# A change to a kernel

A Trainium2 kernel in raw Bass. Each change is traced through the code before it is run; then its result is given, and at the end why.

## The inputs

From the reference program:

~~~python
D_MODEL = 1024
BATCH = 1
SEQ = 128
DEPTH = 1
DEC_BATCH = 1
DEC_SEQ = 256
PAST_LEN = 128
GRID_W = 64
D_CONV = D_MODEL
D_RNN = D_MODEL
N_RNN_HEADS = 8
RNN_HEAD_DIM = D_RNN // N_RNN_HEADS
CONV_MIX_W = 3
CONV_MIX_LEFT = 1
RNN_CONV_W = 4
RNN_CONV_LEFT = 2
RG_C = 8.0
N_GROUPS = 4
EXPERTS_PER_GROUP = 8
N_EXPERTS = N_GROUPS * EXPERTS_PER_GROUP
TOP_K = 2
D_EXPERT = 512
EPS = 1e-6
D_IN = 3 * D_CONV + 2 * D_RNN + 2 * D_MODEL
IN_SPLITS = (D_CONV, 2 * D_CONV, 3 * D_CONV, 3 * D_CONV + D_RNN, 3 * D_CONV + 2 * D_RNN,
             3 * D_CONV + 2 * D_RNN + D_MODEL)
F32 = jnp.float32
kernel_name = 'hybrid_conv_rglru_hmoe_diffusion_step'
~~~

The reference program's inputs, by name, type and shape:

~~~text
x_prompt: float32 [1, 128, 1024]
x_sample: float32 [1, 256, 1024]
state_rnn: float32 [1, 1, 2, 1024]
c: float32 [1, 1024]
c_ctx: float32 [1024]
w_ada: float32 [1, 1024, 6144]
b_ada: float32 [1, 6144]
g_norm1: float32 [1, 1024]
g_norm2: float32 [1, 1024]
w_in: float32 [1, 1024, 7168]
conv_w: float32 [1, 3, 1024]
w_conv_out: float32 [1, 1024, 1024]
rnn_conv_w: float32 [1, 4, 1024]
rnn_conv_b: float32 [1, 1024]
w_gate_a: float32 [1, 2, 8, 128, 128]
b_gate_a: float32 [1, 2, 1024]
w_gate_x: float32 [1, 2, 8, 128, 128]
b_gate_x: float32 [1, 2, 1024]
lam: float32 [1, 2, 1024]
w_rnn_out: float32 [1, 1024, 1024]
w_o: float32 [1, 1024, 1024]
w_router_group: float32 [1, 1024, 4]
b_router_group: float32 [1, 4]
w_router_expert: float32 [1, 1024, 32]
b_router_expert: float32 [1, 32]
w1: float32 [1, 32, 1024, 512]
w3: float32 [1, 32, 1024, 512]
w2: float32 [1, 32, 512, 1024]
g_final: float32 [1024]
~~~

## The kernel

This version passes the check below. Parts that the changes do not touch are left out, as marked.

~~~python
from contextlib import ExitStack
import concourse.bass as bass
from concourse import mybir
F32 = mybir.dt.float32
F32R = mybir.dt.float32r
U32 = mybir.dt.uint32
I32 = mybir.dt.int32
ALU = mybir.AluOpType
ACT = mybir.ActivationFunctionType
AX_X = mybir.AxisListType.X
P = 128
EPS = 1e-6
RG_C = 8.0
GRID_W = 64
def layer_program(nc, x_prompt, x_sample, state_rnn, c, c_ctx, w_ada, b_ada, g_norm1, g_norm2, w_in,
# ... lines 16 to 18 left out
    D = w_o.shape[1]
    NP_TOK = x_prompt.shape[1]
    NS_TOK = x_sample.shape[1]
    T = NP_TOK + NS_TOK
    TT = T // P
    KD = D // P
    NG = w_router_group.shape[2]
    NE = w_router_expert.shape[2]
    EG = NE // NG
    FE = w1.shape[3]
    JF = FE // P
    assert NP_TOK == P and D == 1024 and FE == 512 and NS_TOK % GRID_W == 0
    CW = 512
# ... lines 32 to 34 left out
    LAP = 8
    SUBS = 3
    QUART = KD * CW // 4
    BANKS = 8
# ... lines 39 to 42 left out
    CG = 1 + NP_TOK + 1 + ROWS * (GRID_W + 1)
    CAP = 64
    OB = 4
    OC = (T - CAP) // OB
    OT = OB * OC
# ... lines 48 to 51 left out
    CVW, RCW, RCB, BGA, BGX, LAM, NPAR = 96, 120, 152, 160, 176, 192, 208
    NPA = 96
# ... lines 54 to 65 left out
    U_COL = {"b": 0, "c": D, "v": 2 * D, "xr": 3 * D, "g": 4 * D, "ma": 5 * D, "mb": 6 * D}
    stream, chunks = [], []
    def add_chunk(kind, half):
        chunks.append((kind, half))
        for m in range(CT):
            stream.append((kind, CT * half + m))
    def add_gates(b):
        for h in (2 * b, 2 * b + 1):
            for d in range(2):
# ... lines 75 to 82 stand in the diff
    START = [("par", 0), ("par", 1), ("adaR", 0), ("xT", 0), ("xT", 1), ("xT", 2), ("xT", 3), ("adaR", 1),
             ("adaC", 0), ("xT", 4), ("xT", 5), ("xT", 6), ("xT", 7), ("adaR", 2), ("adaC", 1),
             ("adaC", 2), ("adaR", 3), ("adaC", 3)]
    stream += START
# ... lines 87 to 110 left out
    N_OF = {s: n for n, s in enumerate(stream)}
# ... lines 112 to 117 left out
    with ExitStack() as ctx:
        def sb(name, shape, dt=F32):
            return ctx.enter_context(nc.sbuf_tensor(name, shape, dt))
        def sem(name):
            return ctx.enter_context(nc.semaphore(name))
        CHUNK = 4 * KD * CW
        HALF = P // 2
        assert CAP == HALF
        TROWS = 80
# ... lines 127 to 141 left out
        cp = over("cp", "cp", [P, 2 * 4 * CG])
        h_hl = over("h_hl", "ra", [P, 2, KD, T], F32R)
        mod_sb = over("mod_sb", "gw", [P, 3, 2, D])
        x_T = over("x_T", "ra", [P, KD, HALF])
# ... lines 146 to 154 left out
        slot6 = over("slot6", "lru", [P, KD * CW], offset=4 * KD * T)
        slot7 = over("slot7", "lru", [P, KD * CW], offset=4 * KD * T + CHUNK)
        row_junk = over("row_junk", "lru", [P, D], offset=4 * KD * T + 2 * CHUNK)
        assert 4 * KD * T + 2 * CHUNK + 4 * D <= sizes["lru"] + sizes["sub"]
        oh = sb("oh", [P, 2 * TT * 2 * NE + TT * NE + TT * 2 * 2 * CAP])
        pT = sb("pT", [P, NPAR])
        ident = sb("ident", [P, P])
        ones = sb("ones", [P, P])
        before = sb("before", [P, P])
# ... lines 164 to 169 stand in the diff
        A1 = sb("A1", [P, KD, 2])
        sp = sb("sp", [P, 6, 16])
        rate = sb("rate", [P, 2, 16])
        stc = sb("stc", [P, 16])
        stat = sb("stat", [P, 3, 3, TT])
# ... lines 175 to 178 left out
        rt = sb("rt", [P, TT, 64])
        rti = sb("rti", [P, TT, 16], U32)
        rank = sb("rank", [P, TT, 2])
# ... lines 182 to 187 left out
        weight_col = sb("weight_col", [CAP, 4])
        idx = [sb(f"idx{s}", [CAP, 1], U32) for s in range(2)]
# ... lines 190 to 192 left out
        bank = [ctx.enter_context(nc.psum_tensor(f"bank{i}", [P, 512], F32)) for i in range(BANKS)]
        x_in_rows = xcy[:, 0:TT * D].rearrange("p (t d) -> p t d", t=TT)
        oh_u = oh[:, :].bitcast(U32)
        n_oh = TT * 2 * NE
        pick = oh[:, 0:n_oh].rearrange("p (t k e) -> p t k e", t=TT, k=2)
        tok_oh = oh[:, n_oh:2 * n_oh].rearrange("p (t k e) -> p t k e", t=TT, k=2)
# ... lines 199 to 204 stand in the diff
        G1, A2, B2 = mod_sb[:, 0], mod_sb[:, 1], mod_sb[:, 2]
        x_rows = hg[:, :].rearrange("p (t d) -> p t d", t=TT)
        xc = xcy[:, :].rearrange("p (k t) -> p k t", k=KD)
# ... lines 208 to 213 left out
        xs = lru[:, 0:TT * D].rearrange("p (t d) -> p t d", t=TT)
        junk = lru[:, TT * D:TT * D + D]
        SA = lru[:, 0:KD * T].rearrange("p (k t) -> p k t", k=KD)
# ... lines 217 to 220 left out
        gfin = cp[:, 2 * D:3 * D]
# ... lines 222 to 232 left out
        h2 = xcy[:, 0:2 * D].rearrange("p (b d) -> p b d", b=2)
        x1T = xcy[:, 2 * D:3 * D].rearrange("p (k t) -> p k t", k=KD)
# ... lines 235 to 259 left out
        tile_done = sem("tile_done")
        bank_free = [sem(f"bank_free{s}") for s in range(BANKS)]
# ... lines 262 to 294 left out
        mod_out = sem("modulation_out")
        mod_in = [sem(f"modulation_in{v}") for v in range(4)]
        gfin_in = sem("g_final_in")
# ... lines 298 to 303 stand in the diff
        both_ready = sem("both_ready")
        wr_ready = sem("router_times_gain")
        places_ready = sem("places_ready")
        step_p = sem("gpsimd_step")
        onehots_ready = sem("onehots_ready")
# ... lines 309 to 315 left out
        idx_ready = sem("idx_ready")
        gathers_begun = sem("gathers_begun")
        xg_in = [sem(f"xg_in{s}") for s in range(2)]
        xg_used = sem("xg_transposed")
        xT_a = sem("x_blocks_by_scalar")
        xT_v = sem("x_blocks_by_vector")
# ... lines 322 to 362 left out
        def wait_tile(eng, name):
            eng.wait_ge(tile_done, N_OF[name] + 1)
        def wait_read(eng, name):
            n = N_OF[name]
            eng.wait_ge(bank_free[n % BANKS], n // BANKS + 1)
# ... lines 368 to 398 left out
                wait_tile(eng, ("wo", TT - 1, chunks[n][1]))
# ... lines 400 to 417 left out
        def wait_weights(eng, i, s, w):
            n = moe_slot(s, w)
            before_moe = N1 // SLOTS if n in IN_RING else 0
            eng.wait_ge(moe_landed[n], 16 * (i * (3 * LAP // MSLOTS) + (3 * s + w) // MSLOTS + 1 + before_moe))
        @block.sync
        def _(eng):
# ... lines 424 to 451 left out
            wait_tile(eng, ("yb", KD - 1))
            eng.wait_ge(mod_out, 16)
            def load_mod(v, dst):
                eng.dma_start(dst, mod_rows_v[:, v, :].partition_broadcast(P)).then_inc(mod_in[v], 16)
# ... lines 456 to 475 left out
            load(1, 1, 2)
            wait_chunk_used(eng, N1 - SLOTS + 3)
            load(2, 2, 0)
# ... lines 479 to 484 stand in the diff
                multiplied_in(e - 3)
                load(e, s, 0)
                multiplied_out(e - 3)
# ... lines 488 to 490 left out
            for s in range(3, LAP):
                load_expert(s, s)
            with eng.Fori(1, NE // LAP) as i:
                for s in range(LAP):
                    load_expert(i * LAP + s, s)
# ... lines 496 to 512 left out
        def _(eng):
            eng.memset(ident[:, :], 0.0).then_inc(consts, 1)
            eng.memset(ones[:, :], 1.0).then_inc(consts, 1)
# ... lines 516 to 518 left out
            eng.affine_select(out=before[:, :], in_=ones[:, :], compare_op=ALU.is_gt, fill=0.0,
                              base=0, pattern=[[1, P]], channel_multiplier=-1).then_inc(consts, 1)
            eng.iota(iota[:, :], pattern=[[1, T]], base=0, channel_multiplier=0,
                     allow_small_or_imprecise_dtypes=True).then_inc(consts, 1)
            eng.iota(tok[:, :, :], pattern=[[0, 2], [P, TT]], base=-UNUSED, channel_multiplier=1,
# ... lines 524 to 530 stand in the diff
                                       bounds_check=T - 1, oob_is_err=False).then_inc(xg_in[s], 16)
            def token_column(e, s):
                eng.tensor_copy(token_col[:, s:s + 1], slot_token[:, bass.ds(e, 1)]).then_inc(token_cols, 1)
# ... lines 534 to 536 left out
                write_lo(eng, q, lo_p)
            steps = [0]
            def then(ins):
# ... lines 540 to 578 stand in the diff
                    weight_column(i * 4 + s, s)
            eng.wait_ge(added, 6 * (NE - 1))
            for b in range(2, 4):
                eng.wait_ge(gated, 6 * (NE - 1) + b + 1)
                rows = x_rows[:, b // 2, (b % 2) * CW:(b % 2 + 1) * CW]
                eng.tensor_tensor(rows, rows, last_gated[:, b - 2, :], ALU.add).then_inc(added_last, 1)
            eng.wait_ge(flag_ready, 1)
            most = eng.value_load(flag[0:1, 0:1], min_val=0, max_val=T)
            with eng.If(most > CAP):
# ... lines 588 to 610 left out
        def _(eng):
            def open_tile(name):
                n = N_OF[name]
                if n >= BANKS:
                    eng.wait_ge(bank_free[n % BANKS], n // BANKS)
                return bank[n % BANKS]
            def transpose_params(j):
                rows = (NPA, NPAR - NPA)[j]
                ps = open_tile(("par", j))
                eng.wait_ge(params_in[j], 16 * (7 if j == 0 else 6))
                eng.transpose(ps[:, 0:rows], par_rows[0:rows, j, :], ident[0:rows, 0:rows])\
                    .then_inc(tile_done, 1)
            def transpose_x(k):
                ps = open_tile(("xT", k))
                eng.wait_ge(xs_ready, TT)
                for t in range(TT):
                    mm = eng.transpose(ps[:, t * P:(t + 1) * P], xs[:, t, k * P:(k + 1) * P], ident[:, :])
                mm.then_inc(tile_done, 1)
            def ada_rows(j):
# ... lines 630 to 633 left out
                for k in range(KD):
                    g = 32 * (k % 4)
                    mm = eng.matmul(ps[g:g + 32, :], cvec[:, k, :], slot_k(n)[:, k, :], start=(k < 4), stop=(k >= 4))
                mm.then_inc(tile_done, 1)
            def ada_columns(j):
                ps = open_tile(("adaC", j))
                rows = arow[:, j, :] if j < 4 else arow_late
                eng.wait_ge(selectors, 1)
                wait_read(eng, ("adaR", j))
                for m in range(CT):
                    mm = eng.matmul(ps[:, 2 * m:2 * m + 2], rows[:, m * P:(m + 1) * P], selc[:, :],
                                    start=True, stop=True)
                mm.then_inc(tile_done, 1)
# ... lines 647 to 653 left out
            def router_constants():
# ... lines 655 to 658 left out
                for cnd in range(2):
                    for k in range(KD):
                        mm = eng.matmul(ps[:, 64 * cnd:64 * cnd + NG + NE], mod2[:, cnd, 1, k:k + 1].to_broadcast([P, P]),
                                        wr[:, k, :], start=(k == 0), stop=(k == KD - 1))
                mm.then_inc(tile_done, 1)
            def first_project(kind, x):
# ... lines 665 to 673 left out
                for m in range(SUBS):
                    wait_split(eng, m)
                    for k in range(KD):
                        mm = eng.matmul(tiles[m][:, 0:T], pairs[m][:, 1, k, :], x[:, 0, k, :],
# ... lines 678 to 680 left out
            def project(kind, half, x, ms=range(CT), ready=None):
                for m in ms:
                    ps = open_tile((kind, CT * half + m))
                    q = quarter_of(kind, CT * half + m)
                    _, pair = quarter(q)
                    wait_split(eng, q)
                    for k in range(KD):
# ... lines 688 to 691 left out
                        mm = eng.matmul(ps[:, 0:T], pair[:, 0, k, :], x[:, 0, k, :],
                                        start=False, stop=(k == KD - 1))
                    mm.then_inc(tile_done, 1)
            def gates(b):
                for h in (2 * b, 2 * b + 1):
                    eng.wait_ge(xc_ready, h + 1)
                    for d in range(2):
                        for x in range(2):
                            ps = open_tile(("gate", h, d, x))
                            eng.matmul(ps[:, 0:TG], gw[:, x, d, h, :], xc[:, h, :],
                                       start=True, stop=True).then_inc(tile_done, 1)
# ... lines 703 to 730 left out
            eng.transpose(ps[0:16, 0:P], stc[:, :], ident[:, :]).then_inc(tile_done, 1)
            def out_rows(t, half, between=()):
                ps = open_tile(("wo", t, half))
                n = C_OF[("wo", half)]
                wait_chunk(eng, n)
                for k in range(KD):
                    if t == 0 and half == 0:
                        eng.wait_ge(merged_ready, k + 1)
                    if k == KD // 2:
                        for name in between:
                            tile_work[name[0]](*name[1:])
                    mm = eng.matmul(ps[:, :], SA[:, k, t * P:(t + 1) * P], slot_k(n)[:, k, :],
                                    start=(k == 0), stop=(k == KD - 1))
                mm.then_inc(tile_done, 1)
            def transpose_x1(t, half):
                ps = open_tile(("x1T", t, half))
                eng.wait_ge(x1_ready, 2 * t + half + 1)
                for m in range(4):
                    k = 4 * half + m
                    mm = eng.transpose(ps[:, m * P:(m + 1) * P], x_rows[:, t, k * P:(k + 1) * P], ident[:, :])
                mm.then_inc(tile_done, 1)
            def route(t):
                ps = open_tile(("route", t))
                eng.wait_ge(wr_ready, 2)
                for k in range(KD):
                    if k % 4 == 0:
                        wait_read(eng, ("x1T", t, k // 4))
# ... lines 758 to 763 stand in the diff
                for u in range(t):
                    eng.matmul(ps[:, 0:NE], ones[:, :], both[:, u, :], start=(u == 0), stop=False)
                eng.matmul(ps[:, 0:NE], before[:, :], both[:, t, :], start=(t == 0), stop=True)\
                    .then_inc(tile_done, 1)
            def count_tokens():
                ps = open_tile(("count",))
                for t in range(TT):
# ... lines 771 to 796 stand in the diff
                for k in range(KD):
                    b, m = k // 4, k % 4
                    mm = eng.transpose(bank[b][:, m * P:m * P + TROWS], rows[0:TROWS, k, :], ident[0:TROWS, 0:TROWS])
                mm.then_inc(xg_used, 1)
            def sum_weights():
                eng.wait_ge(weights_ready, TT)
                for t in range(TT):
                    for k in range(2):
                        mm = eng.matmul(bank[7][0:CAP, 0:NE], rank_oh[:, t, k, 0, :], pick[:, t, k, :],
                                        start=(t == 0 and k == 0), stop=(t == TT - 1 and k == 1))
                mm.then_inc(weights_done, 1)
            def spread(i, s, e, bs):
                eng.wait_ge(y_lo_done, e + 1)
                eng.wait_ge(onehot_ready, e + 1)
                for b in bs:
# ... lines 812 to 814 left out
                    elif b == 2:
                        eng.wait_ge(slot_weights, 1)
                    eng.matmul(bank[SPREAD[b % 3]][:, :], token_oh[s % 2][:, t * P:(t + 1) * P], y_hl[:, half, :],
# ... lines 818 to 825 stand in the diff
                w1_k, w3_k = (moe_slots[moe_slot(s, w)].rearrange("p (k n) -> p k n", k=KD) for w in range(2))
                ps = bank[2]
# ... lines 828 to 833 stand in the diff
            def z_times(i, s, e, first):
                eng.wait_ge(zT_in, e + 1)
                if not first:
# ... lines 837 to 839 left out
                ps = bank[4]
                for j in range(JF):
                    eng.matmul(ps[0:HALF, :], zT_buf[:, j * HALF:(j + 1) * HALF], w[:, j, 0:CW],
                               start=(j == 0), stop=(j == JF - 1))
                    mm = eng.matmul(ps[HALF:P, :], zT_buf[:, j * HALF:(j + 1) * HALF], w[:, j, CW:D],
                                    start=(j == 0), stop=(j == JF - 1))
                mm.then_inc(y_done, 1)
            def transpose_z(e):
                eng.wait_ge(z_ready, e + 1)
                rows = z_rows.rearrange("t (j p) -> t j p", j=JF)
                for j in range(JF):
                    mm = eng.transpose(bank[6][:, j * P:j * P + TROWS], rows[0:TROWS, j, :], ident[0:TROWS, 0:TROWS])
                mm.then_inc(zT_done, 1)
            def expert(i, s, last=False):
                e = i * LAP + s
                first = isinstance(i, int) and i == 0 and s == 0
                def spread_before(bs):
                    if not first:
# ... lines 858 to 872 stand in the diff
                for s in range(LAP):
                    expert(i, s)
            for s in range(LAP):
                expert(NE // LAP - 1, s, last=(s == LAP - 1))
            spread(NE // LAP - 1, LAP - 1, NE - 1, range(6))
            eng.wait_ge(flag_ready, 1)
            most = eng.value_load(flag[0:1, 0:1], min_val=0, max_val=T)
            with eng.If(most > CAP):
                eng.wait_ge(added, 6 * NE - 2)
                eng.wait_ge(added_last, 2)
                for b in range(OB):
                    for t in range(TT):
                        for k in range(2):
                            eng.wait_ge(o_onehot, (b * TT + t) * 2 + k + 1)
                            mm = eng.matmul(bank[0][0:OC, b * NE:(b + 1) * NE],
                                            orank[:, b * OC:(b + 1) * OC], tok_oh[:, t, k, :],
                                            start=(t == 0 and k == 0), stop=(t == TT - 1 and k == 1))
                            mm.then_inc(o_table, 1)
                eng.wait_ge(o_list, 1)
                with eng.Fori(0, NE) as e:
                    eng.wait_ge(o_xg_in, e * (16 * OB) + 16 * OB)
                    for b in range(OB):
                        rows = oxg[0:OC, b, :].rearrange("t (p k) -> t k p", k=KD)
                        eng.wait_ge(o_xgT, e * (2 * OB) + 2 * b + 1)
                        for k in range(KD):
                            mm = eng.transpose(bank[k // 4][:, (k % 4) * OC:(k % 4 + 1) * OC],
                                               rows[:, k, :], ident[0:OC, 0:OC])
                        mm.then_inc(o_trans, 1)
# ... lines 901 to 903 left out
                    for j in range(JF):
                        eng.wait_ge(o_z, e * JF + j + 1)
                        for m in range(2):
                            w = ring[:, m, :].rearrange("p (k n) -> p k n", k=KD)
                            for k in range(KD):
                                mm = eng.matmul(bank[2 + m][:, 0:OT], w[:, k, j * P:(j + 1) * P],
                                                oxgT[:, k, :], start=(k == 0), stop=(k == KD - 1))
                            mm.then_inc(o_prod, 1)
# ... lines 912 to 914 left out
                    for b in range(OB):
                        eng.wait_ge(o_y, e * (2 * OB) + 2 * b + 1)
                        for half in range(2):
                            for j in range(JF):
                                mm = eng.matmul(bank[4 + half][0:OC, :], oz[:, j, b * OC:(b + 1) * OC],
                                                w[:, j, half * 512:(half + 1) * 512],
                                                start=(j == 0), stop=(j == JF - 1))
                        mm.then_inc(o_down, 1)
        @block.scalar
        def _(eng):
            steps = [0]
            def then(ins):
                ins.then_inc(step_a, 1)
                steps[0] += 1
                eng.wait_ge(step_a, steps[0])
            def tile(name):
                n = N_OF[name]
                eng.wait_ge(tile_done, n + 1)
                return bank[n % BANKS], bank_free[n % BANKS]
            fed = [0]
            def feed(last_q):
                while fed[0] <= min(last_q, NQ - 1):
# ... lines 937 to 941 left out
                    eng.activation(pair[:, 0], src, ACT.Copy).then_inc(hi_ready, 1)
# ... lines 943 to 1095 left out
            for kind, dst in (("ma", SA), ("mb", SB)):
                for k in range(KD):
# ... lines 1098 to 1102 left out
                    if kind == "mb":
                        eng.wait_ge(hg_ready, KD)
                        eng.activation(hs_hl[:, 0, k, :], hs[:, k, :], ACT.Copy).then_inc(act_hi, 1)
# ... lines 1106 to 1108 left out
            for k in range(KD):
                feed_behind("yb", k)
                if k == CT - 1:
                    ps, free = tile(("modT",))
                    eng.activation(mod_rows, ps[0:2 * 4 * KD, 0:P], ACT.Copy).then_inc(free, 1)
                    wait_read(eng, ("modT",))
                    eng.dma_start(mod_dram[:, :], mod_rows).then_inc(mod_out, 16)
                if k == 2:
                    for kk in range(KD):
                        wait_read(eng, ("b", kk))
                        eng.activation(h_hl[:, 0, kk, :], ya_in[:, kk, :], ACT.Copy).then_inc(act_hi, 1)
# ... lines 1120 to 1126 stand in the diff
            eng.dma_start(state_new[0, 0].rearrange("d (k p) -> (d k) p", p=P), st_sb)\
                .then_inc(state_out, 16)
            def x1_copy(t, half):
                ps, free = tile(("x1T", t, half))
                if half == 0 and t >= 1:
                    wait_tile(eng, ("route", t - 1))
                eng.activation(x1T[:, 4 * half:4 * half + 4, :].rearrange("p k t -> p (k t)"),
                               ps[:, :], ACT.Copy).then_inc(free, 1)
            def square(t):
                eng.wait_ge(x1_ready, 2 * t + 2)
                eng.activation(row_junk[:, :], x_rows[:, t, :], ACT.Square, accum_out=stat[:, 1, 0, t:t + 1])\
# ... lines 1138 to 1142 left out
            def store(t):
                eng.wait_ge(h2_ready, t + 1)
                eng.dma_start(h2_dram[t * P:(t + 1) * P, :], h2[:, t % 2, :]).then_inc(h2_out[t], 16)
            def top_exps(t):
                eng.wait_ge(tops_ready, t + 1)
                eng.activation(rt[:, t, 0:NG], lg[:, t, 0:NG], ACT.Exp, bias=rt[:, t, 32:33],
                               accum_out=rt[:, t, 33:34])
                eng.activation(rt[:, t, 34:35], rt[:, t, 35:36], ACT.Exp).then_inc(texp_ready, 1)
# ... lines 1151 to 1153 left out
            x1_copy(0, 1)
            square(1)
            root(1)
# ... lines 1157 to 1172 stand in the diff
                eng.wait_ge(zT_done, e + 1)
                eng.activation(zT_buf[:, :].rearrange("p (j t) -> p j t", j=JF),
                               bank[6][:, :].rearrange("p (j t) -> p j t", j=JF)[:, :, 0:HALF], ACT.Copy)\
                    .then_inc(zT_in, 1)
            def y_hi(i, s, e):
# ... lines 1178 to 1180 left out
                for half in range(2):
                    rows = slice(half * HALF, (half + 1) * HALF)
                    eng.activation(y_hl[rows, half, :], bank[4][rows, :], ACT.Copy).then_inc(y_hi_done, 1)
            def expert(i, s, last=False):
                e = i * LAP + s
                eng.wait_ge(h13_done, e + 1)
                if not (isinstance(i, int) and i == 0 and s == 0):
                    eng.wait_ge(z_ready, e)
                eng.activation(sil, bank[2][HALF:P, :], ACT.Silu).then_inc(silu_done, 1)
                if not last:
# ... lines 1191 to 1197 stand in the diff
                for s in range(LAP):
                    expert(i, s)
            for s in range(LAP):
                expert(NE // LAP - 1, s, last=(s == LAP - 1))
            eng.wait_ge(flag_ready, 1)
            most = eng.value_load(flag[0:1, 0:1], min_val=0, max_val=T)
            with eng.If(most > CAP):
                with eng.Fori(0, NE) as e:
                    for b in range(OB):
                        eng.wait_ge(o_trans, e * OB + b + 1)
                        eng.activation(oxgT[:, 0:4, b * OC:(b + 1) * OC],
                                       bank[0][:, 0:4 * OC].rearrange("p (k t) -> p k t", k=4),
                                       ACT.Copy).then_inc(o_xgT, 1)
                    for j in range(JF):
                        eng.wait_ge(o_prod, e * (2 * JF) + 2 * j + 1)
                        eng.wait_ge(o_z, e * JF + j + 1)
                        eng.activation(osil, bank[2][:, 0:OT], ACT.Silu).then_inc(o_silu, 1)
                    for b in range(OB):
                        eng.wait_ge(o_down, e * OB + b + 1)
                        eng.activation(oy[0:OC, 0:512], bank[4][0:OC, :], ACT.Copy).then_inc(o_y, 1)
# ... lines 1218 to 1237 left out
        def _(eng):
            steps = [0]
            def then(ins):
                ins.then_inc(step_v, 1)
                steps[0] += 1
                eng.wait_ge(step_v, steps[0])
            def tile(name):
                n = N_OF[name]
                eng.wait_ge(tile_done, n + 1)
                return bank[n % BANKS], bank_free[n % BANKS]
            eng.memset(cvec[:, :, :], 0.0).then_inc(cvec_zero, 1)
# ... lines 1249 to 1255 left out
            def mean_square(norm, sl):
                eng.tensor_scalar(stat[:, norm, 1, sl], stat[:, norm, 0, sl], 1.0 / D, EPS,
                                  ALU.mult, ALU.add).then_inc(mean_ready, 1)
# ... lines 1259 to 1271 left out
            def ada_columns(j):
                ps, free = tile(("adaC", j))
                bias = pT[:, BADA + CT * j:BADA + CT * (j + 1)]
                for cnd in range(2):
# ... lines 1276 to 1279 left out
                    last = eng.tensor_tensor(
# ... lines 1281 to 1293 left out
            for cnd in range(2):
                last = eng.scalar_tensor_tensor(out=A1[:, :, cnd], in0=mod[:, KD:2 * KD, cnd], scalar=1.0,
# ... lines 1296 to 1301 left out
            for k in range(KD + 1):
                if k < KD:
                    wait_read(eng, ("xT", k))
                    for cnd, (a, b) in enumerate(((0, NP_TOK), (NP_TOK, T))):
                        last = eng.tensor_scalar(xTr[:, k, a:b], xTr[:, k, a:b], A1[:, k, cnd:cnd + 1],
# ... lines 1307 to 1458 left out
            def router_constants():
                ps, free = tile(("rc",))
                eng.wait_ge(bias_in, 32)
                for cnd in range(2):
                    last = eng.tensor_tensor(rc[:, cnd, :], ps[:, 64 * cnd:64 * cnd + NG + NE], br[:, :], ALU.add)
                last.then_inc(free, 1)
# ... lines 1465 to 1467 left out
                ps, free = tile(("yb", k))
# ... lines 1469 to 1473 left out
            for k in range(KD):
# ... lines 1475 to 1478 left out
                wait_read(eng, ("yb", k))
                eng.tensor_tensor(SA[:, k, :], SA[:, k, :], SB[:, k, :], ALU.add).then_inc(merged_ready, 1)
            def residual(t, half):
                cnd = 0 if t == 0 else 1
                cols = slice(half * CW, (half + 1) * CW)
                ps, free = tile(("wo", t, half))
                if half or t:
                    eng.wait_ge(x1_ready, 2 * t + half)
                eng.tensor_tensor(wo_tmp, ps[:, :], G1[:, cnd, cols], ALU.mult).then_inc(free, 1)
                eng.wait_ge(free, N_OF[("wo", t, half)] // BANKS + 1)
                eng.tensor_tensor(x_rows[:, t, cols], x_rows[:, t, cols], wo_tmp, ALU.add).then_inc(x1_ready, 1)
            def mean(t):
                eng.wait_ge(ssq_ready, TT + t + 1)
                mean_square(1, slice(t, t + 1))
            def over_root(t):
                eng.wait_ge(rms_ready, t + 2)
# ... lines 1495 to 1506 stand in the diff
                ps, free = tile(("route", t))
                wait_read(eng, ("rc",))
                eng.scalar_tensor_tensor(out=lg[:, t, 0:NG], in0=ps[:, 0:NG], scalar=stat[:, 1, 0, t:t + 1],
                                         in1=rc[:, cnd, 0:NG], op0=ALU.mult, op1=ALU.add)
                eng.scalar_tensor_tensor(out=le[:, t, :], in0=ps[:, NG:NG + NE], scalar=stat[:, 1, 0, t:t + 1],
                                         in1=rc[:, cnd, NG:], op0=ALU.mult, op1=ALU.add).then_inc(free, 1)
                wait_read(eng, ("route", t))
# ... lines 1514 to 1516 left out
                then(eng.tensor_scalar(r[:, 40:40 + NG], iota[:, 0:NG], r[:, 36:37], -3.0e38, ALU.not_equal, ALU.mult))
# ... lines 1518 to 1523 left out
                for k in range(2):
                    last = eng.tensor_scalar(pick[:, t, k, :], iota[:, 0:NE], r[:, 46 + k:47 + k], None,
# ... lines 1526 to 1532 left out
            def weights(t):
                r = rt[:, t, :]
                eng.wait_ge(texp_ready, t + 1)
                then(eng.tensor_scalar(r[:, 48:49], r[:, 34:35], 1.0, None, ALU.add))
                then(eng.tensor_tensor(r[:, 49:50], r[:, 48:49], r[:, 33:34], ALU.mult))
                then(eng.reciprocal(wts[:, t, 0:1], r[:, 49:50]))
                then(eng.tensor_tensor(wts[:, t, 1:2], wts[:, t, 0:1], r[:, 34:35], ALU.mult))
                for k in range(2):
                    last = eng.tensor_scalar(pick[:, t, k, :], pick[:, t, k, :], wts[:, t, k:k + 1], None, ALU.mult)
# ... lines 1542 to 1557 stand in the diff
            eng.wait_ge(x_again, 32)
            eng.wait_ge(consts, 6)
            residual(0, 0)
# ... lines 1561 to 1575 stand in the diff
            mean(2)
            over_root(2)
            choose(2)
            norm2(2)
            place(2)
            ps, free = tile(("count",))
            eng.reduce_max(cmax[:, :], ps[:, 0:NE], AX_X).then_inc(free, 1)
            wait_read(eng, ("count",))
            eng.tensor_copy(flag[:, :], cmax[:, :]).then_inc(flag_ready, 1)
            ps, free = tile(("list",))
# ... lines 1586 to 1592 stand in the diff
                eng.wait_ge(token_cols, e + 1)
                if not (isinstance(e, int) and e < 2):
                    eng.wait_ge(spread_done, e * 6 - 6)
                eng.tensor_scalar(token_oh[s % 2][:, :], iota[:, :], token_col[:, s % 4:s % 4 + 1], None, ALU.is_equal)\
                    .then_inc(onehot_ready, 1)
            def y_lo(e):
                for half in range(2):
                    rows, others = (slice(h * HALF, (h + 1) * HALF) for h in (half, 1 - half))
                    eng.wait_ge(y_hi_done, e * 2 + half + 1)
                    last = eng.tensor_tensor(y_hl[others, half, :], bank[4][rows, :], y_hl[rows, half, :].bitcast(F32),
                                             ALU.subtract)
                last.then_inc(y_lo_done, 1)
            def add_spread(i, s, e, bs):
                def gate(b):
# ... lines 1607 to 1610 left out
                    eng.tensor_tensor(y_gated[:, b % 3, :], bank[SPREAD[b % 3]][:, :],
                                      G2[:, 0 if t == 0 else 1, half * CW:(half + 1) * CW], ALU.mult).then_inc(gated, 1)
                def add(b):
# ... lines 1614 to 1617 left out
                    rows = x_rows[:, t, half * CW:(half + 1) * CW]
                    eng.tensor_tensor(rows, rows, y_gated[:, b % 3, :], ALU.add).then_inc(added, 1)
# ... lines 1620 to 1623 left out
            def expert(i, s, last=False):
                e = i * LAP + s
                first = isinstance(i, int) and i == 0 and s == 0
# ... lines 1627 to 1630 left out
                if not first:
                    eng.wait_ge(zT_done, e)
                eng.scalar_tensor_tensor(out=z, in0=bank[2][0:HALF, :].rearrange("t (p j) -> t p j", j=JF),
# ... lines 1634 to 1636 left out
                if not last:
                    rows_copy(e + 1)
                if not first:
                    add_spread(i if s else i - 1, (s - 1) % LAP, e - 1, range(3, 6))
                token_onehot(e, s)
                y_lo(e)
            rows_copy(0)
            for t in range(TT):
                weights(t)
            eng.wait_ge(weights_done, 1)
            eng.tensor_copy(slot_weight[:, :], bank[7][0:CAP, 0:NE]).then_inc(slot_weights, 1)
            eng.wait_ge(mod_in[3], 16)
            for s in range(LAP):
                expert(0, s)
            with eng.Fori(1, NE // LAP - 1) as i:
                for s in range(LAP):
                    expert(i, s)
            for s in range(LAP):
                expert(NE // LAP - 1, s, last=(s == LAP - 1))
            def gate_last(b):
# ... lines 1657 to 1661 left out
                eng.tensor_tensor(dst, bank[SPREAD[b % 3]][:, :],
                                  G2[:, 0 if t == 0 else 1, half * CW:(half + 1) * CW], ALU.mult).then_inc(gated, 1)
            def add_last(b):
# ... lines 1665 to 1668 left out
                rows = x_rows[:, t, half * CW:(half + 1) * CW]
                eng.tensor_tensor(rows, rows, part, ALU.add).then_inc(added, 1)
# ... lines 1671 to 1680 left out
            eng.wait_ge(gfin_in, 16)
            def add_experts(t, w, done, then):
# ... lines 1683 to 1686 left out
                eng.tensor_tensor(x_rows[:, t, :], x_rows[:, t, :], y0, ALU.add).then_inc(done, 1)
            eng.wait_ge(flag_ready, 1)
            most = eng.value_load(flag[0:1, 0:1], min_val=0, max_val=T)
            with eng.If(most > CAP):
# ... lines 1691 to 1702 left out
                eng.tensor_scalar(olist_f, bank[0][0:OC, 0:OB * NE], float(UNUSED), None, ALU.add).then_inc(o_list, 1)
# ... lines 1704 to 1708 left out
                with eng.Fori(0, NE) as e:
# ... lines 1710 to 1714 left out
                    for j in range(JF):
                        eng.wait_ge(o_silu, e * JF + j + 1)
                        eng.wait_ge(o_prod, e * (2 * JF) + 2 * j + 2)
                        eng.tensor_tensor(oz[:, j, :], bank[3][:, 0:OT], osil, ALU.mult).then_inc(o_z, 1)
# ... lines 1719 to 1777 left out
~~~

## The check

Each version is built for the chip and then run in the instruction-level simulator with its race detector on. The run must end, and the outputs must be finite and agree with the reference within bounds. A version can fail by a data race, a semaphore race, a deadlock, NaN or inf, wrong values, a read of memory that it has not written, or a refusal by the build. The simulator fills memory that was never written with NaN and refuses most reads of bytes that still belong to an earlier tile.

## Change 1, to the kernel above

~~~diff
--- before.py
+++ after.py
@@ -75,8 +75,8 @@
                 for x in range(2):
                     stream.append(("gate", h, d, x))
     WO_ON = [("wo", 0, 0), ("wo", 0, 1), ("x1T", 0, 0), ("x1T", 0, 1), ("wo", 1, 0), ("route", 0), ("wo", 1, 1),
-             ("wo", 2, 0), ("x1T", 1, 0), ("x1T", 1, 1), ("rank", 0), ("route", 1), ("x1T", 2, 0), ("wo", 2, 1),
-             ("rank", 1), ("x1T", 2, 1), ("route", 2), ("rank", 2), ("count",), ("list",)]
+             ("rank", 0), ("x1T", 1, 0), ("x1T", 1, 1), ("wo", 2, 0), ("route", 1), ("x1T", 2, 0), ("wo", 2, 1),
+             ("rank", 1), ("x1T", 2, 1), ("route", 2), ("rank", 2), ("count",), ("x0",), ("list",)]
     assert TT == 3
     W_IN = [("xr", 0), 0, ("xr", 1), ("c", 0), 1, ("v", 0), ("b", 0), 2, ("g", 0), ("c", 1), 3, ("v", 1),
             ("b", 1), ("g", 1), ("ma", 0), ("ma", 1), ("mb", 0), ("mb", 1)]
@@ -164,6 +164,7 @@
         iota = sb("iota", [P, T])
         tok = sb("tok", [P, 2, TT])
         cvec = sb("cvec", [P, KD, 32])
+        assert TT * CAP <= 32 * KD
         selc = sb("selc", [P, 2])
         mod = sb("mod", [P, 2 * KD, 2])
         mod2 = sb("mod2", [P, 2, 4, KD])
@@ -199,6 +200,8 @@
         both = oh[:, 2 * n_oh:2 * n_oh + TT * NE].rearrange("p (t e) -> p t e", t=TT)
         rank_oh = oh[:, 2 * n_oh + TT * NE:2 * n_oh + TT * NE + TT * 2 * 2 * CAP]\
             .rearrange("p (t k c r) -> p t k c r", t=TT, k=2, c=2)
+        sel = cvec[:, :, :].rearrange("p k n -> p (k n)")[:, 0:TT * CAP].rearrange("p (t c) -> p t c", t=TT)
+        x1_gained = cp[:, 2 * D:3 * D]
         rc = pT[:, 0:2 * (NG + NE)].rearrange("p (c e) -> p c e", c=2)
         xTr = hg[:, :].rearrange("p (k t) -> p k t", k=KD)
         gw = gate_w[:, :].rearrange("p (x d h j) -> p x d h j", x=2, d=2, h=KD)
@@ -298,6 +301,9 @@
         state_out = sem("state_out")
         x1_ready = sem("x1_ready")
         h2_ready = sem("h2_ready")
+        x1_gain = sem("x1_times_gain")
+        sel_ready = sem("first_expert_onehots")
+        x0_used = sem("first_rows_used")
         h2_out = [sem(f"h2_out{t}") for t in range(TT)]
         tops_ready = sem("tops_ready")
         texp_ready = sem("top_exps_ready")
@@ -479,6 +485,7 @@
             eng.wait_ge(h2_ready, TT)
             load(2, 2, 1)
             load_mod(3, G2)
+            eng.dma_start(gfin, g_final.partition_broadcast(P)).then_inc(gfin_in, 16)
             multiplied_in(0)
             load(2, 2, 2)
             def load_expert(e, s):
@@ -524,7 +531,7 @@
                      allow_small_or_imprecise_dtypes=True).then_inc(consts, 1)
             def gather(e, s):
                 eng.tensor_copy(idx[s][:, :], lists[:, bass.ds(e, 1)]).then_inc(idx_ready, 1)
-                eng.wait_ge(idx_ready, e + 1)
+                eng.wait_ge(idx_ready, e)
                 eng.sem_inc(gathers_begun, 1)
                 eng.indirect_dma_start(out=xg[0:CAP, s, :], out_offset=None, in_=h2_dram[:, :],
                                        in_offset=bass.IndirectOffsetOnAxis(ap=idx[s][:, 0:1], axis=0),
@@ -540,39 +547,49 @@
                 ins.then_inc(step_p, 1)
                 steps[0] += 1
                 eng.wait_ge(step_p, steps[0])
-            def places(t):
-                r = rt[:, t, :]
+            def times_gain(t, half):
+                cols = slice(half * CW, (half + 1) * CW)
+                eng.wait_ge(x1_ready, 2 * t + half + 1)
+                if t:
+                    eng.wait_ge(h2_ready, t)
+                eng.tensor_tensor(x1_gained[:, cols], x_rows[:, t, cols], A2[:, 0 if t == 0 else 1, cols],
+                                  ALU.mult).then_inc(x1_gain, 1)
+            def token_rows(t):
                 eng.wait_ge(both_ready, t + 1)
-                then(eng.tensor_scalar(r[:, 52:54], r[:, 46:48], float(NE // 2), 2.0, ALU.is_lt, ALU.mult))
-                eng.tensor_scalar(r[:, 50:52], r[:, 46:48], float(NE // 2), float(CAP - 1), ALU.is_ge, ALU.mult)
-                then(eng.tensor_scalar(r[:, 52:54], r[:, 52:54], -1.0, None, ALU.add))
-                for k in range(2):
-                    eng.tensor_scalar(rank_oh[:, t, k, :, :], iota[:, 0:CAP].unsqueeze(1).to_broadcast([P, 2, CAP]),
-                                      r[:, 52 + k:53 + k], r[:, 50 + k:51 + k], ALU.mult, ALU.add)
                 for k in range(2):
                     last = eng.tensor_scalar(tok_oh[:, t, k, :], pick[:, t, k, :], tok[:, k, t:t + 1], None,
                                              ALU.mult)
                 last.then_inc(places_ready, 1)
-            for t in range(TT):
-                places(t)
+            wait_read(eng, ("yb", KD - 1))
+            eng.wait_ge(mod_in[2], 16)
+            times_gain(0, 0)
+            times_gain(0, 1)
+            times_gain(1, 0)
+            token_rows(0)
+            times_gain(1, 1)
+            times_gain(2, 0)
+            token_rows(1)
+            times_gain(2, 1)
+            token_rows(2)
             wait_read(eng, ("list",))
             eng.wait_ge(flag_ready, 1)
             for t in range(TT):
                 eng.wait_ge(h2_out[t], 16)
-            for e in range(2):
-                gather(e, e)
-                token_column(e, e)
+            token_column(0, 0)
+            gather(1, 1)
+            token_column(1, 1)
             eng.wait_ge(slot_weights, 1)
             for e in range(2):
                 weight_column(e, e)
             for e in range(2, 4):
-                eng.wait_ge(xg_used, e - 1)
+                if e >= 3:
+                    eng.wait_ge(xg_used, e - 2)
                 gather(e, e % 2)
                 token_column(e, e)
                 weight_column(e, e)
             with eng.Fori(1, NE // 4) as i:
                 for s in range(4):
-                    eng.wait_ge(xg_used, i * 4 + (s - 1))
+                    eng.wait_ge(xg_used, i * 4 + (s - 2))
                     gather(i * 4 + s, s % 2)
                     eng.wait_ge(z_ready, i * 4 + (s - 3))
                     token_column(i * 4 + s, s)
@@ -758,6 +775,18 @@
                     mm = eng.matmul(ps[:, 0:NG + NE], x1T[:, k, :], wr_gain[:, 0 if t == 0 else 1, k, :],
                                     start=(k == 0), stop=(k == KD - 1))
                 mm.then_inc(tile_done, 1)
+            def first_rows(t, ks=range(KD)):
+                ps = bank[N_OF[("x0",)] % BANKS]
+                if t == 0 and ks[0] == 0:
+                    open_tile(("x0",))
+                rows = h2[:, t % 2, :].rearrange("t (p k) -> t k p", k=KD)
+                eng.wait_ge(sel_ready, t + 1)
+                eng.wait_ge(h2_ready, t + 1)
+                for k in ks:
+                    mm = eng.matmul(ps[:, k * HALF:(k + 1) * HALF], rows[:, k, :], sel[:, t, :],
+                                    start=(t == 0 and k == 0), stop=(t == TT - 1 and k == KD - 1))
+                if ks[-1] == KD - 1:
+                    mm.then_inc(tile_done if t == TT - 1 else x0_used, 1)
             def rank_tokens(t):
                 ps = open_tile(("rank", t))
                 eng.wait_ge(both_ready, t + 1)
@@ -771,26 +800,45 @@
                     mm = eng.matmul(ps[:, 0:NE], ones[:, :], both[:, t, :], start=(t == 0),
                                     stop=(t == TT - 1))
                 mm.then_inc(tile_done, 1)
-            def list_tokens():
-                ps = open_tile(("list",))
-                eng.wait_ge(onehots_ready, TT)
-                for t in range(TT):
+            def list_tokens(ts):
+                ps = bank[N_OF[("list",)] % BANKS]
+                if ts[0] == 0:
+                    open_tile(("list",))
+                eng.wait_ge(onehots_ready, ts[-1] + 1)
+                eng.wait_ge(places_ready, ts[-1] + 1)
+                for t in ts:
                     for k in range(2):
                         mm = eng.matmul(ps[:, 0:NE], rank_oh[:, t, k, :, :].rearrange("p c r -> p (c r)"), tok_oh[:, t, k, :],
                                         start=(t == 0 and k == 0), stop=(t == TT - 1 and k == 1))
-                mm.then_inc(tile_done, 1)
-            tile_work = {"wo": out_rows, "x1T": transpose_x1, "route": route, "rank": rank_tokens,
-                         "count": count_tokens, "list": list_tokens}
-            between = {("wo", 1, 0): [("x1T", 0, 0), ("x1T", 0, 1)], ("wo", 2, 1): [("x1T", 2, 0)]}
-            inside = [name for names in between.values() for name in names]
-            for name in WO_ON:
-                if name in between:
-                    out_rows(*name[1:], between[name])
-                elif name not in inside:
-                    tile_work[name[0]](*name[1:])
-            for b in range(BANKS):
-                uses = (len(stream) - b + BANKS - 1) // BANKS
-                eng.wait_ge(bank_free[b], uses)
+                if ts[-1] == TT - 1:
+                    mm.then_inc(tile_done, 1)
+            def out_with_transposes(t, half, *blocks):
+                out_rows(t, half, [("x1T", *b) for b in blocks])
+            tile_work = {"x1T": transpose_x1}
+            out_rows(0, 0)
+            out_rows(0, 1)
+            out_with_transposes(1, 0, (0, 0), (0, 1))
+            route(0)
+            out_rows(1, 1)
+            rank_tokens(0)
+            out_with_transposes(2, 0, (1, 0), (1, 1))
+            route(1)
+            out_with_transposes(2, 1, (2, 0))
+            rank_tokens(1)
+            first_rows(0, range(0, 4))
+            transpose_x1(2, 1)
+            route(2)
+            first_rows(0, range(4, KD))
+            first_rows(1)
+            list_tokens(range(0, 2))
+            rank_tokens(2)
+            count_tokens()
+            first_rows(2)
+            list_tokens(range(2, 3))
+            def banks_read(which):
+                for b in which:
+                    uses = (len(stream) - b + BANKS - 1) // BANKS
+                    eng.wait_ge(bank_free[b], uses)
             def transpose_rows(e, s, land):
                 eng.wait_ge(xg_in[s], land)
                 rows = xg[:, s, :].rearrange("t (p k) -> t k p", k=KD)
@@ -818,8 +866,8 @@
                                start=True, stop=True).then_inc(spread_done, 1)
             def hidden(i, s, e, first, between):
                 eng.wait_ge(xT_a, e + 1)
-                eng.wait_ge(xT_v, e + 1)
                 if not first:
+                    eng.wait_ge(xT_v, e)
                     eng.wait_ge(z_ready, e)
                 wait_weights(eng, i, s, 0)
                 wait_weights(eng, i, s, 1)
@@ -828,6 +876,8 @@
                 for k in range(KD):
                     if k == 3:
                         between()
+                    if first and k == 4:
+                        banks_read((N_OF[("x0",)] % BANKS,))
                     eng.matmul(ps[HALF:P, :], x_T[:, k, :], w1_k[:, k, :], start=(k == 0), stop=(k == KD - 1))
                     mm = eng.matmul(ps[0:HALF, :], x_T[:, k, :], w3_k[:, k, :], start=(k == 0), stop=(k == KD - 1))
                 mm.then_inc(h13_done, 1)
@@ -858,15 +908,14 @@
                         spread(i if s else i - 1, (s - 1) % LAP, e - 1, bs)
                 hidden(i, s, e, first, lambda: spread_before(range(3)))
                 if first:
+                    banks_read(range(BANKS))
                     sum_weights()
                 if not last:
-                    transpose_rows(e + 1, 1 - s % 2, 16 * (i * (LAP // 2) + (s + 1) // 2 + 1))
+                    transpose_rows(e + 1, 1 - s % 2, 16 * (i * (LAP // 2) + (s + 1) // 2 + (1 - s % 2)))
                 spread_before(range(3, 6))
                 transpose_z(e)
                 z_times(i, s, e, first)
-            for _ in range(4):
-                eng.matmul(bank[7][:, 0:T], ones[:, :], iota[:, :], start=True, stop=True)
-            transpose_rows(0, 0, 16)
+            banks_read((2,))
             for s in range(LAP):
                 expert(0, s)
             with eng.Fori(1, NE // LAP - 1) as i:
@@ -1120,7 +1169,6 @@
             follow("ya", 0)
             follow("ya", 1)
             wait_tile(eng, ("yb", KD - 1))
-            eng.dma_start(gfin, g_final.partition_broadcast(P)).then_inc(gfin_in, 16)
             ps, free = tile(("state",))
             eng.activation(st_sb, ps[0:16, 0:P], ACT.Copy).then_inc(free, 1)
             wait_read(eng, ("state",))
@@ -1157,16 +1205,20 @@
             store(0)
             x1_copy(1, 0)
             x1_copy(1, 1)
+            store(1)
             x1_copy(2, 0)
             square(2)
             x1_copy(2, 1)
             root(2)
-            store(1)
             store(2)
+            ps, free = tile(("x0",))
+            for half, done in enumerate((xT_a, free)):
+                eng.activation(x_T[:, 4 * half:4 * half + 4, :].rearrange("p k t -> p (k t)"),
+                               ps[:, 4 * HALF * half:4 * HALF * (half + 1)], ACT.Copy).then_inc(done, 1)
             for t in range(TT):
                 top_exps(t)
             def rows_copy(e):
-                eng.wait_ge(xg_used, e + 1)
+                eng.wait_ge(xg_used, e)
                 eng.activation(x_T[:, 0:4, :], bank[0][:, :].rearrange("p (m t) -> p m t", m=4)[:, :, 0:HALF], ACT.Copy)\
                     .then_inc(xT_a, 1)
             def zT_copy(e):
@@ -1191,7 +1243,6 @@
                     rows_copy(e + 1)
                 zT_copy(e)
                 y_hi(i, s, e)
-            rows_copy(0)
             for s in range(LAP):
                 expert(0, s)
             with eng.Fori(1, NE // LAP - 1) as i:
@@ -1495,12 +1546,13 @@
                 then(eng.reciprocal(stat[:, 1, 0, t:t + 1], stat[:, 1, 2, t:t + 1]))
             def norm2(t):
                 cnd = 0 if t == 0 else 1
+                eng.wait_ge(x1_gain, 2 * t + 2)
                 if t >= 2:
                     eng.wait_ge(h2_out[t - 2], 16)
-                then(eng.scalar_tensor_tensor(out=h2[:, t % 2, :], in0=x_rows[:, t, :],
-                                              scalar=stat[:, 1, 0, t:t + 1], in1=A2[:, cnd, :],
-                                              op0=ALU.mult, op1=ALU.mult))
-                eng.tensor_tensor(h2[:, t % 2, :], h2[:, t % 2, :], B2[:, cnd, :], ALU.add).then_inc(h2_ready, 1)
+                    eng.wait_ge(x0_used, t - 1)
+                eng.scalar_tensor_tensor(out=h2[:, t % 2, :], in0=x1_gained,
+                                         scalar=stat[:, 1, 0, t:t + 1], in1=B2[:, cnd, :],
+                                         op0=ALU.mult, op1=ALU.add).then_inc(h2_ready, 1)
             def choose(t):
                 r, u = rt[:, t, :], rti[:, t, :]
                 cnd = 0 if t == 0 else 1
@@ -1542,16 +1594,18 @@
                 last.then_inc(weights_ready, 1)
             def place(t):
                 ps, free = tile(("rank", t))
-                eng.wait_ge(x1_ready, min(2 * t + 5, 2 * TT))
+                then(eng.tensor_copy(rt[:, t, 55:56], ps[:, 0:1]))
+                eng.tensor_scalar(sel[:, t, :], iota[:, 0:CAP], rt[:, t, 55:56], both[:, t, 0:1],
+                                  ALU.is_equal, ALU.mult).then_inc(sel_ready, 1)
+                eng.wait_ge(x1_ready, 4 if t == 0 else 2 * TT)
                 for k in range(2):
                     ins = eng.tensor_tensor(rank_m[:, k, :], ps[:, 0:NE], pick[:, t, k, :], ALU.mult)
                 ins.then_inc(free, 1)
                 wait_read(eng, ("rank", t))
                 then(eng.reduce_sum(rank[:, t, :], rank_m[:, :, :], AX_X))
-                eng.wait_ge(places_ready, t + 1)
                 for k in range(2):
-                    last = eng.tensor_scalar(rank_oh[:, t, k, :, :], rank_oh[:, t, k, :, :], rank[:, t, k:k + 1],
-                                             None, ALU.is_equal)
+                    last = eng.tensor_scalar(rank_oh[:, t, k, :, :], iota[:, 0:CAP].unsqueeze(1).to_broadcast([P, 2, CAP]),
+                                             rank[:, t, k:k + 1], None, ALU.is_equal)
                 last.then_inc(onehots_ready, 1)
             for v in range(3):
                 eng.wait_ge(mod_in[v], 16)
@@ -1561,15 +1615,15 @@
             residual(0, 1)
             mean(0)
             over_root(0)
+            residual(1, 0)
             norm2(0)
-            residual(1, 0)
             choose(0)
             residual(1, 1)
             mean(1)
             over_root(1)
+            place(0)
+            norm2(1)
             residual(2, 0)
-            norm2(1)
-            place(0)
             choose(1)
             residual(2, 1)
             place(1)
@@ -1586,7 +1640,7 @@
             eng.tensor_scalar(slot_token[:, :], ps[:, 0:NE], float(UNUSED), None, ALU.add)
             eng.tensor_scalar(lists[:, :], ps[0:CAP, 0:NE], float(UNUSED), None, ALU.add).then_inc(free, 1)
             def rows_copy(e):
-                eng.wait_ge(xg_used, e + 1)
+                eng.wait_ge(xg_used, e)
                 eng.tensor_copy(x_T[:, 4:8, :], bank[1][:, :].rearrange("p (m t) -> p m t", m=4)[:, :, 0:HALF])\
                     .then_inc(xT_v, 1)
             def token_onehot(e, s):
~~~

### Trace

1. Hunks in order.
- `WO_ON`: rank 0 moves ahead, `("x0",)` is added before `("list",)`; tile numbers and banks shift.
- `cvec` assert; `sel` aliases `cvec`, `x1_gained` aliases `cp[:, 2*D:3*D]`, as `gfin` does.
- New semaphores `x1_gain`, `sel_ready`, `x0_used`.
- Sync: the `gfin` load is issued after `h2_ready >= TT`.
- GpSimd: `gather` waits `idx_ready >= e`; `places` becomes `times_gain` and `token_rows`; `gather(0, 0)` is dropped; `xg_used` waits fall by one.
- Tensor: `first_rows` is added, `list_tokens` is split, the order is explicit, `banks_read` replaces the final wait; `hidden` waits `xT_v >= e`; landing counts change; `transpose_rows(0, 0, 16)` and the four bank 7 matmuls go.
- Scalar: `gfin` load removed, `store(1)` moved, x0 copied into `x_T`, `rows_copy` waits `xg_used >= e`, call `rows_copy(0)` removed.
- Vector: `norm2` reads `x1_gained`; `place` writes `sel` and builds `rank_oh` directly; order changed; `rows_copy` waits `xg_used >= e`.

2. Does `tile_done` still count in stream order? The 21 entries end route2 = 16, rank2 = 17, count = 18, x0 = 19, list = 20 (relative indices). The PE increments for wo00, wo01, x1T00, x1T01, wo10, route0, wo11, rank0, x1T10, x1T11, wo20, route1, x1T20, wo21, rank1, x1T21, route2, rank2, count, x0 (on `first_rows(2)`), list. That matches; the x1T blocks inside a `wo` finish before it.

3. Can x0 share a bank with a tile opened while it accumulates? Index 19 has the bank of index 11, route1, and `open_tile(("x0",))` waits for its reader `choose(1)`. Tiles 15, 16, 17, 18 and 20 lie in other banks. `start` is true only for t = 0, k = 0, so the other columns find cleared bits and overwrite, then add. The Trainium skill's PSUM page names this as a working idiom for disjoint columns.

4. Is there a cycle? `norm2(0)` waits `x1_gain >= 2`, which needs `x1_ready` 1 and 2, after residual(0, *). `norm2(1)` waits 4; GpSimd passes `times_gain(1, 0)` on `h2_ready >= 1`, `token_rows(0)` on `choose(0)`, and `times_gain(1, 1)` on `x1_ready >= 4`, all earlier in the Vector stream. `place(0)` waits `x1_ready >= 4`, reached after residual(1, 1). `place(1)` waits 6, after residual(2, 1). `list_tokens(range(0, 2))` needs `place(1)` and `token_rows(1)`, the latter behind `times_gain(2, 0)` with `h2_ready >= 2`. `norm2(2)` needs `x0_used >= 1`, from `first_rows(0, range(4, KD))`, which the PE issues after route2; choose(2) comes before `norm2(2)`. No cycle in these lines.

5. Buffers. `x1_gained` ends at float 3072 and `cp` holds 2·4·390 = 3120. `times_gain(t)` overwrites after `h2_ready >= t`; the `gfin` load follows `h2_ready >= 3`. `h2[0]` is rewritten for t = 2 only after `h2_out[0]` and `x0_used >= 1`. `sel` takes 192 of 256 floats of `cvec`, whose ada matmuls ended long before. `both[:, t, 0:1]` is ordered by the rank tile, which waited `both_ready`. GpSimd operands `x_rows`, A2 and `x1_gained` are all SBUF.

6. Gather counts. `gather(1, 1)` makes `idx_ready` 1 and waits 1. Expert 0 transposes e = 1 from slot 1 with 16·(0 + 0 + 1) = 16; s = 1 transposes e = 2 from slot 0 with 16·(0 + 1 + 0) = 16, which is slot 0's first gather. s = 7, i = 0 transposes e = 8 from slot 0: 16·4, the fourth of 2, 4, 6, 8. `gather(3)` waits `xg_used >= 1`, the transpose of expert 1. Consistent with one transpose fewer.

7. The ranks of experts 16 to 31 are no longer reversed. `list_tokens` and `sum_weights` both use the same `rank_oh`, and `slot_token` comes from the same product, so slot order stays consistent.

8. Who fills `x_T` for expert 0? Scalar does: after `tile(("x0",))` it copies columns 0:4 with `xT_a` and columns 4:8 with `free`. The PE waits `xT_a >= 1`, and at k = 4 `banks_read` of x0's bank. The scalar call `rows_copy(0)` is deleted. What of the Vector call? After its `expert` definition the Vector stream reads
`rows_copy(0)`
`for t in range(TT):`
`weights(t)`
and no hunk reaches those lines: the last Vector hunk ends at `def token_onehot`. So the call stays.

9. What does that call now do? Its wait is `eng.wait_ge(xg_used, e)` with e = 0, passed at once. It then copies `bank[1]` into `x_T[:, 4:8, :]` and increments `xT_v`. It stands after Vector's read of the list tile, so it is ordered after x0's matmuls, but against Scalar's write of the same `x_T[:, 4:8, :]` there is no wait either way: Scalar's second copy signals only `bank_free` of x0's bank, and Vector does not wait on that at this point. Two engines write the same bytes, unordered.

10. Does the PE order it? `hidden(0)` reads `x_T[:, k, :]` for k = 4..7 after x0's bank is free, and skips `xT_v` because `if not first:` guards it. `banks_read` counts do not include this copy either, since `rows_copy` does not increment `bank_free`. So the Vector write also races with the PE's read. Bank 1 gets no protection from it: `transpose_rows(1, ...)` writes bank 1 with nothing waiting for this read.

11. Middle trip: the extra increment shifts `xT_v`. Expert 1 waits `xT_v >= 1`, and `rows_copy(0)` alone supplies 1, while the copy that belongs to expert 1, `rows_copy(1)`, brings it to 2. `hidden(1)` may therefore read columns 4:8 before Vector's copy of expert 1's rows. In the passing code the wait was `e + 1`, matching the call; the change lowered the wait and kept the call.

12. Could it be harmless? If the Vector copy lands last, columns 4:8 of expert 0 hold an old tile of bank 1, giving wrong values; if it lands first, expert 0 survives, but the writes are still unordered. The race detector is on, and the conflicting accesses come before any output is compared.

13. Ranking: the unordered writes of `x_T[:, 4:8, :]` by Scalar and Vector come first and exist on every schedule. Next are the PE reads of `x_T` and the bank 1 conflict, then the `xT_v` count short by one for every later expert. Wrong values would follow only if the race went unreported. No wait among the printed lines can block on the extra increment, so a hang is unlikely. The forecast is a data race.

Verdict before the run: it fails with a data race (chance of passing: 4 in 100).

### Result

The version failed with a data race.

~~~text
RaceCondition: Single-core race (core 0)
WRITE(x_T_54) without proper synchronization with prior op READ(x_T_54) which is PE instruction #2093, but this WRITE is only synchronized with PE instructions through #2083.
Prior Instruction I-3226 :  PE Matmult out=[dt.float32@bank2_set:[[512, 64], [1, 512]]] in=[dt.float32@ring_49_set+6144:[[16384, 128], [1, 512]], dt.float32@x_T_54_set+256:[[512, 128], [1, 64]]] start_tensor_calc=False stop_tensor_calc=False tile_size=(128, 64) tile_position=(0, 0) 
Current Instruction I-6913 : DVE TensorCopy wait:S[xg_transposed]>=0 out=[dt.float32@x_T_54_set+256:[[512, 128], [1, 256]]] in=[dt.float32@bank1_set:[[512, 128], [128, 4], [1, 64]]]  update:S[x_blocks_by_vector]++1
~~~

## Trying a fix

Step 10 of the trace found it: the uncounted `rows_copy(0)` is the TensorCopy with `S[xg_transposed]>=0`, writing `x_T` from +256. PE #2093 reads there (k = 4, W3); Vector is synchronized only through #2083. The leftover Vector call must go, as Scalar's did.

~~~diff
--- before.py
+++ after.py
@@ -1695,5 +1695,4 @@
                 token_onehot(e, s)
                 y_lo(e)
-            rows_copy(0)
             for t in range(TT):
                 weights(t)
~~~

Without the call, expert 0 takes `x_T` from Scalar's two copies alone. `rows_copy(1)` then brings `xT_v` to 1, which `hidden(1)` awaits, and every later count follows. Bank 1 loses its unprotected reader too. No wait needs the removed increment. The remaining risk is a second fault hidden behind the stop, in the alias of `x1_gained`, the new gather counts or left-out lines; the printed counts agree, so a pass is likely. Chance of passing: 88 in 100.

The patched version passed the check.

The pass confirms the cure: Vector's surviving call was the fault. No order is added and nothing of the change is given up; the patched version was not run on a chip. No other place needs the same mending. Two wordings of the try need mending. "uncounted" holds for `bank_free` alone, since `rows_copy` ends in `.then_inc(xT_v, 1)`. "unprotected reader" is false: `transpose_rows(1, ...)` follows `sum_weights`, whose `weights_ready` wait covers the bank 1 read.

## Why change 1 failed

One engine's write must be synchronized with another engine's earlier reads of its bytes; the Trainium skill's overview page calls unsynced concurrent access a real hazard. Before the change, `xg_used >= 1` put the copy after the PE's transposes, and `xT_v >= e + 1` put the PE's reads after the copy. On a chip the engines run independently and meet only through semaphores, so stale bank 1 data can overwrite expert 0's rows; harm is likely, not run.

The trace in hindsight. The forecast was right. Steps 8 to 10 decided it: the surviving call, its wait of 0, and the unordered PE read, which is the pair reported. Step 9's Scalar and Vector write pair, which step 13 ranked first, is not shown by the message. Step 11's count is right as arithmetic, and the patched version lacks the extra increment, since its first `xT_v` increment comes from `rows_copy(1)`.

False are the end of 10, the conclusion of 11, and 13 where it repeats them. In 10, `transpose_rows(1, ...)` does wait for the bank 1 read: `sum_weights`, just before it on the PE, waits `weights_ready` for TT, and Vector's `weights(t)` calls stand after `rows_copy(0)`. In 11, `hidden(1)` cannot read columns 4:8 before `rows_copy(1)`: at k = 3 `between()` calls `spread` for expert 0, which waits `y_lo_done` for 1, and Vector runs `y_lo(0)` after `rows_copy(1)`.

Step 12 leaves out a third order, in which the copy lands after the PE's reads and expert 0 keeps its right values.

To carry over. When the first trip of a pipelined copy is replaced by another producer and its waits are lowered by one, check that the old first call is removed on every engine that made it, or is ordered before the new producer's writes, since a wait of `>= 0` holds nothing back.
